# A change to a kernel

A Trainium2 kernel in Tile. Each change is traced through the code before it is run; then its result is given, and at the end why.

## The inputs

From the reference program:

~~~python
D_MODEL = 1024
BATCH = 1
SEQ = 1024
DEPTH = 2
N_HEADS = 8
N_KV_HEADS = 2
HEAD_DIM = 64
ATTN_WIDTH = N_HEADS * HEAD_DIM
KV_WIDTH = N_KV_HEADS * HEAD_DIM
WINDOW = 128
ROT_DIM = HEAD_DIM // 4
ROPE_THETA = 500000.0
HGRN_HEADS = 4
HGRN_HEAD_DIM = 128
HGRN_WIDTH = HGRN_HEADS * HGRN_HEAD_DIM
CHUNK = 64
NORM_EPS = 1e-6
MASK_VALUE = -1e30
SPLITS = (ATTN_WIDTH, KV_WIDTH, KV_WIDTH, ATTN_WIDTH,
          HGRN_WIDTH, HGRN_WIDTH, HGRN_WIDTH, HGRN_WIDTH,
          D_MODEL, D_MODEL)
IN_WIDTH = 2 * ATTN_WIDTH + 2 * KV_WIDTH + 4 * HGRN_WIDTH + 2 * D_MODEL
kernel_name = 'hybrid_swa_sink_hgrn2_gated_merge'
_drawn_inputs = setup_inputs
def setup_inputs(seed: int = 0) -> dict:
    key = jax.random.key(seed)
    ks = jax.random.split(key, 12)
    f32 = jnp.float32
    x = jax.random.normal(ks[0], (BATCH, SEQ, D_MODEL), f32)
    offsets = jax.random.randint(ks[1], (BATCH, 1), 0, 1024, dtype=jnp.int32)
    positions = (jnp.arange(SEQ, dtype=jnp.int32)[None, :] + offsets).astype(jnp.int32)
    norm_w = 1.0 + 0.02 * jax.random.normal(ks[2], (DEPTH, D_MODEL), f32)
    w_in = jax.random.normal(ks[3], (DEPTH, D_MODEL, IN_WIDTH), f32) * D_MODEL ** -0.5
    attn_sinks = 0.5 * jax.random.normal(ks[4], (DEPTH, N_HEADS), f32)
    hgrn_norm_w = 1.0 + 0.02 * jax.random.normal(ks[5], (DEPTH, HGRN_HEAD_DIM), f32)
    w_up_attn = jax.random.normal(ks[6], (DEPTH, ATTN_WIDTH, D_MODEL), f32) * ATTN_WIDTH ** -0.5
    w_up_hgrn = jax.random.normal(ks[7], (DEPTH, HGRN_WIDTH, D_MODEL), f32) * HGRN_WIDTH ** -0.5
    w_out = jax.random.normal(ks[8], (DEPTH, D_MODEL, D_MODEL), f32) * D_MODEL ** -0.5
    lb_logits = 0.1 * jax.random.normal(ks[9], (DEPTH, HGRN_WIDTH), f32)
    final_norm_w = 1.0 + 0.02 * jax.random.normal(ks[10], (D_MODEL,), f32)
    return {'x': x, 'positions': positions, 'norm_w': norm_w, 'w_in': w_in,
            'attn_sinks': attn_sinks, 'hgrn_norm_w': hgrn_norm_w, 'w_up_attn': w_up_attn,
            'w_up_hgrn': w_up_hgrn, 'w_out': w_out, 'lb_logits': lb_logits,
            'final_norm_w': final_norm_w}
def setup_inputs(seed=0):
    import zlib
    import numpy as np
    out = dict(_drawn_inputs(seed))
    spreads = {}
    factors = {'norm_w': 4.126,
     'attn_sinks': 27.08,
     'hgrn_norm_w': 6.191,
     'lb_logits': 8.0,
     'final_norm_w': 8.545}
    for name, (base, spread) in spreads.items():
        noise = np.random.default_rng([zlib.crc32(name.encode()), seed]).standard_normal(out[name].shape)
        drawn = base * np.exp(spread * noise) if base else spread * noise
        out[name] = __import__('jax').numpy.asarray(drawn.astype(out[name].dtype))
    for name, factor in factors.items():
        out[name] = (out[name] * factor).astype(out[name].dtype)
    return out
~~~

## The kernel

This version passes the check below. Parts that the changes do not touch are left out, as marked.

~~~python
import math
from contextlib import ExitStack
import numpy as np
import concourse.bass as bass
import concourse.tile as tile
from concourse import mybir
from concourse._compat import with_exitstack
F32 = mybir.dt.float32
F32R = mybir.dt.float32r
I32 = mybir.dt.int32
AF = mybir.ActivationFunctionType
ALU = mybir.AluOpType
AX = mybir.AxisListType
P = 128
T = 1024
D = 1024
DEPTH = 2
NB = T // P
KT = D // P
NH = 8
HD = 64
NHG = 4
EPS = 1e-6
THETA = 500000.0
HALF = 8
IN_W = 5376
OQ, OKV, OZ, OQH, OF, OI, OG, OGA, OGH = 0, 512, 768, 1280, 1792, 2304, 2816, 3328, 4352
NLEV = 7
NSLOT = 39
NPAIR = 15
AHEAD = (12, 11)
TURN = 9
GATE = (7, 8, 9, 10)
FILL = {14: 0, 15: 2, 16: 2, 19: 0, 21: 2, 24: 0}
@with_exitstack
def trunk_kernel(ctx, tc, x, positions, norm_w, w_in, attn_sinks, hgrn_norm_w, w_up_attn,
# ... lines 37 to 39 left out
    V, S, G, PE = nc.vector, nc.scalar, nc.gpsimd, nc.tensor
    cp = ctx.enter_context(tc.tile_pool(name="cp", bufs=1))
    wp = ctx.enter_context(tc.tile_pool(name="wp", bufs=2))
    sp = ctx.enter_context(tc.tile_pool(name="sp", bufs=NSLOT))
    ap_ = ctx.enter_context(tc.tile_pool(name="ap", bufs=2))
    st = ctx.enter_context(tc.tile_pool(name="st", bufs=3))
    hp = ctx.enter_context(tc.tile_pool(name="hp", bufs=4))
    dp = ctx.enter_context(tc.tile_pool(name="dp", bufs=1, space=bass.MemoryType.DRAM))
    pj = ctx.enter_context(tc.tile_pool(name="pj", bufs=3, space=bass.MemoryType.PSUM))
    ps = ctx.enter_context(tc.tile_pool(name="ps", bufs=5, space=bass.MemoryType.PSUM))
    def slot(shape, name, dt=F32):
        return sp.tile(shape, dt, tag="slot", name=name)
    def bank(shape, name):
        return ps.tile(shape, F32, tag="bank", name=name)
    def wait_too(ins, other):
        tc.add_manual_dep(ins.ins, other.ins.name,
                          mybir.DependencyInfo(mybir.DependencyClass.Sync, mybir.DependencyReason.DATA),
                          reason="together")
    def bcast_row(row, nm):
        t = slot([P, D], nm)
        nc.sync.dma_start(t, row.rearrange("(o d) -> o d", o=1).broadcast_to([P, D]))
        return t
# ... lines 62 to 66 left out
    junk = cp.tile([P, D], F32, name="junk")
    V.memset(junk[:, 0:1], 1.0)
    S.activation(junk[:, 0:1], junk[:, 0:1], AF.Sqrt)
    def load_x(b, L):
        xn = slot([P, D], f"x_{L}_{b}")
        nc.sync.dma_start(xn, (x[0] if L == 0 else xd)[b * P:(b + 1) * P])
        return xn
    def load_chunk(w, c0, nm, k=KT, wide=False):
        raw = slot([P, k, P], f"wr_{nm}") if wide else wp.tile([P, k, P], F32, tag="wraw", name=f"wr_{nm}", bufs=3)
        nc.sync.dma_start(raw, w[:, c0:c0 + P].rearrange("(k p) c -> p k c", p=P))
        return raw
    xns = [load_x(0, 0)]
    wt = cp.tile([P, KT], F32, name="wt")
    nc.sync.dma_start(wt, norm_w[0].rearrange("(k p) -> p k", p=P))
    xns.append(load_x(1, 0))
    ident = cp.tile([P, P], F32, name="ident")
# ... lines 83 to 86 left out
    wb = bcast_row(norm_w[0], "nw_0")
    raws += [load_chunk(w_in[0], (qkv[0][0], qkv[3][0], qkv[4][0], OGA)[j], f"p0_{j}", wide=j > 1) for j in range(2, 4)]
    xns += [load_x(b, 0) for b in range(2, NB)]
    xd = dp.tile([T, D], F32, name="xd")
    def rsqrt(ssum, n, scale, nm, root=False):
        ms = st.tile([P, NB], F32, tag="ms", name=f"ms_{nm}")[:, :n]
        V.tensor_scalar(out=ms, in0=ssum, scalar1=scale, scalar2=EPS, op0=ALU.mult, op1=ALU.add)
        y = st.tile([P, NB], F32, tag="y", name=f"y_{nm}")[:, :n]
        t = st.tile([P, NB], F32, tag="yt", name=f"yt_{nm}")[:, :n]
        if root:
            S.activation(t, ms, AF.Sqrt)
            V.reciprocal(y, t)
        else:
            yi = st.tile([P, NB], I32, tag="yi", name=f"yi_{nm}")[:, :n]
            V.tensor_scalar(out=yi, in0=ms.bitcast(I32), scalar1=1, scalar2=None, op0=ALU.logical_shift_right)
            V.tensor_scalar(out=y.bitcast(I32), in0=yi, scalar1=-1.0, scalar2=float(0x5F3759DF),
                            op0=ALU.mult, op1=ALU.add)
        for _ in range(1 if root else 3):
            V.tensor_tensor(out=t, in0=y, in1=y, op=ALU.mult)
            V.scalar_tensor_tensor(out=t, in0=t, scalar=-0.5, in1=ms, op0=ALU.mult, op1=ALU.mult)
            V.scalar_tensor_tensor(out=y, in0=t, scalar=1.5, in1=y, op0=ALU.add, op1=ALU.mult)
        return y
    def split_w(raw, nm, shape, eng=V):
        hi = wp.tile(shape, F32R, tag="whi", name=f"whi_{nm}")
        lo = wp.tile(shape, F32R, tag="wlo", name=f"wlo_{nm}")
        S.copy(hi, raw)
        eng.tensor_tensor(out=lo, in0=raw, in1=hi.bitcast(F32), op=ALU.subtract)
        return hi, lo
    def chunk(w, c0, nm, k=KT):
        return split_w(load_chunk(w, c0, nm, k), nm, [P, k, P])
    def proj3(acc, terms):
        n = len(terms)
        for i, (lh, ll, rh, rl) in enumerate(terms):
            PE.matmul(acc, lhsT=ll, rhs=rh, start=i == 0, stop=False)
            PE.matmul(acc, lhsT=lh, rhs=rl, start=False, stop=False)
            PE.matmul(acc, lhsT=lh, rhs=rh, start=False, stop=i == n - 1)
    class HT:
        def __init__(self, nm):
            self.hi = [[slot([P, 2, 512], f"hh_{nm}_{a}_{j}", F32R) for j in range(KT // 2)] for a in range(2)]
            self.lo = [[slot([P, 2, 512], f"hl_{nm}_{a}_{j}", F32R) for j in range(KT // 2)] for a in range(2)]
        def half(self, a, k):
            return self.hi[a][k // 2][:, k % 2], self.lo[a][k // 2][:, k % 2]
        def block(self, b, k):
            a, o = b // 4, (b % 4) * P
            h, l = self.half(a, k)
            return h[:, o:o + P], l[:, o:o + P]
    def norm_scale(xs, wb, nm):
        n = len(xs)
        ss = st.tile([P, NB], F32, tag="ss", name=f"ss_{nm}")[:, :n]
        for j in range(n):
            S.activation(junk, xs[j], AF.Square, accum_out=ss[:, j:j + 1])
        r = rsqrt(ss, n, 1.0 / D, nm)
        for j in range(n):
            V.scalar_tensor_tensor(out=xs[j], in0=xs[j], scalar=r[:, j:j + 1], in1=wb, op0=ALU.mult, op1=ALU.mult)
            yield xs[j]
    class Turned:
        def __init__(self, nm):
            self.t = [[slot([P, 2, 512], f"h32_{nm}_{a}_{j}") for j in range(KT // 2)] for a in range(2)]
    def norm_turn(ys, hT, hF, b0, nm):
        n = 0
        for b, y in enumerate(ys, b0):
            a, o = b // 4, (b % 4) * P
            n += 1
            for g in range(2):
                tp = bank([P, 4, P], f"tp_{nm}_{b}_{g}")
                for j in range(4):
                    k = 4 * g + j
                    PE.transpose(tp[:, j], y[:, k * P:(k + 1) * P], ident)
                for j in range(2):
                    S.copy(hF.t[a][2 * g + j][:, :, o:o + P], tp[:, 2 * j:2 * j + 2])
        a, o = b0 // 4, (b0 % 4) * P
        t = slice(o, o + n * P)
        for kp in range(KT // 2):
            S.copy(hT.hi[a][kp][:, :, t], hF.t[a][kp][:, :, t])
            V.tensor_tensor(out=hT.lo[a][kp][:, :, t], in0=hF.t[a][kp][:, :, t],
                            in1=hT.hi[a][kp][:, :, t].bitcast(F32), op=ALU.subtract)
    def combine(hF, parts, nm):
        for kp in range(2):
# ... lines 165 to 178 left out
    KS, TURNS = ((0, 1, 2, 3), (4, 5, 6, 7)), ((0, 2, 1, 3), (4, 6, 5, 7))
    def pair_first(wh, wl, hT, nm, groups, p1, res, ks=KS):
        for o, n in groups:
            acc = pj.tile([P, n], F32, tag="pj", name=f"pg_{nm}_{o}")
# ... lines 183 to 193 left out
    ORDERED = {V.engine, S.engine, PE.engine}
    def first_tokens(hT, hF, gate_half, first_chunk):
        for b in range(2):
            ss = st.tile([P, NB], F32, tag="ss", name=f"ss_n0_{b}")[:, :1]
# ... lines 198 to 201 left out
        whs = [wp.tile(shape, F32R, tag="whi", name=f"whi_p0_{j}") if j < 2 else
               slot(shape, f"wh_p0_{j}", F32R) for j in range(4)]
        wls = [wp.tile(shape, F32R, tag="wlo", name=f"wlo_p0_{j}") if j < 2 else
               slot(shape, f"wl_p0_{j}", F32R) for j in range(4)]
        def lower(j, eng):
            return eng.tensor_tensor(out=wls[j], in0=raws[j], in1=whs[j].bitcast(F32), op=ALU.subtract)
# ... lines 208 to 220 left out
        def start(j):
            its.append(gate_half(j, aw[j], [(0, 2 * P)], late, KS if j else TURNS))
        def store():
            late.pop(0)()
# ... lines 225 to 235 left out
        def turned(eng, *ks):
            for k in ks:
                dst, src, w = (hF.t[0][k // 2][:, k % 2, t], tps[k // 2][:, k % 2].rearrange("p b q -> p (b q)"),
                               wt[:, k:k + 1])
                if eng is S:
                    S.activation(dst, src, AF.Copy, scale=w)
                else:
                    V.tensor_scalar(out=dst, in0=src, scalar1=w, scalar2=None, op0=ALU.mult)
        sums = {b: st.tile([P, NB], F32, tag="ss", name=f"ss_n0_{b}")[:, :2] for b in (2, 4, 6)}
        def square(b):
            S.activation(junk, xns[b], AF.Square, accum_out=sums[b // 2 * 2][:, b % 2:b % 2 + 1])
        def weigh(b, r):
            for j in range(2):
                V.scalar_tensor_tensor(out=xns[b + j], in0=xns[b + j], scalar=r[:, j:j + 1], in1=wb, op0=ALU.mult,
                                       op1=ALU.mult)
# ... lines 251 to 274 left out
        for kp, src in enumerate(srcs):
# ... lines 276 to 278 left out
        def again(j):
            return gate_half(j, aw[j], [(2 * P, 2 * P)])
        def split_next(j):
            aw.append(first_chunk(0, j, True))
# ... lines 283 to 290 left out
        for kp, src in enumerate(srcs):
# ... lines 292 to 300 left out
    def pair(w, cols, parts, hT, nm, p1, use):
# ... lines 302 to 305 left out
        with ExitStack() as order:
# ... lines 307 to 316 left out
            h2 = wp.tile([P, 4, P], F32R, tag="whalf", name=f"wh_{nm}", bufs=1)
            l2 = wp.tile([P, 4, P], F32R, tag="wlalf", name=f"wl_{nm}", bufs=1)
            split = [S.copy(h2, a22).ins]
            split.append(V.tensor_tensor(out=l2, in0=a22, in1=h2.bitcast(F32), op=ALU.subtract).ins)
        prepared[:] = split
        def times(acc, wh, wl, rhs, start):
            for k in range(4):
                h, l = rhs(k)
                PE.matmul(acc, lhsT=wl[:, k], rhs=h, start=start and k == 0, stop=False, skip_group_check=not start)
                PE.matmul(acc, lhsT=wh[:, k], rhs=l, start=False, stop=False, skip_group_check=not start)
                PE.matmul(acc, lhsT=wh[:, k], rhs=h, start=False, stop=k == 3, skip_group_check=not start)
        def part(i):
            return lambda k: (parts[i][k // 2][0][:, k % 2], parts[i][k // 2][1][:, k % 2])
        def out(c):
            return hp.tile([P, 512], F32, tag="po", name=f"pq_{nm}_{c}")
        def add(out, in0, in1):
            V.tensor_tensor(out=out, in0=in0, in1=in1, op=ALU.add)
        def first(o, acc):
            if p1 is None:
                S.copy(o, acc)
            else:
                add(o, acc, p1)
        B = pj.tile([P, 512], F32, tag="pj", name=f"pb_{nm}")
        C = pj.tile([P, 512], F32, tag="pj", name=f"pc_{nm}")
        if p1 is None:
# ... lines 342 to 344 left out
            A = bank([P, 512], f"pa_{nm}")
# ... lines 346 to 372 left out
    def colsA(wh, wl, hT, nm, use, groups):
        for a, o, n in groups:
            acc = pj.tile([P, n], F32, tag="pj", name=f"pj_{nm}_{a}_{o}")
            terms = []
            for k in range(KT):
                h, l = hT.half(a, k)
                terms.append((wh[:, k], wl[:, k], h[:, o:o + n], l[:, o:o + n]))
            proj3(acc, terms)
            use(a, slice(o, o + n), slice(a * 512 + o, a * 512 + o + n), acc)
    H0, H1 = (0, 0, 512), (1, 0, 512)
    def projA(w, c0, hT, nm, use):
        wh, wl = chunk(w, c0, nm)
        colsA(wh, wl, hT, nm, use, [H0, H1])
    def split_slot(raw, nm, shape):
        hi = slot(shape, f"wh_{nm}", F32R)
        lo = slot(shape, f"wl_{nm}", F32R)
        S.copy(hi, raw)
        V.tensor_tensor(out=lo, in0=raw, in1=hi.bitcast(F32), op=ALU.subtract)
        return hi, lo
    def split_rows(w, c0, n, nm, first=0):
        g = 1024 // n
        res = {}
        for k in range(0, KT, g):
            raw = wp.tile([P, g, n], F32, tag="wraw", name=f"wr_{nm}_{k}", bufs=3)
            nc.sync.dma_start(raw, w[k * P:(k + g) * P, c0:c0 + n].rearrange("(k p) c -> p k c", p=P))
            hi, lo = (split_w if k < first else split_slot)(raw, f"{nm}_{k}", [P, g, n])
            for j in range(g):
                res[k + j] = (hi[:, j], lo[:, j])
        return res
    tabs = [dp.tile([P, T], F32, name=f"tabs_{i}") for i in range(2)]
    made = {}
    def constants():
        ones = cp.tile([P, 32], F32, name="ones")
        G.memset(ones, 1.0)
        side = cp.tile([P, P], F32, name="side")
        nc.sync.dma_start(side, c_side)
        upper = cp.tile([P, P], I32, name="upper")
        nc.sync.dma_start(upper, c_upper)
        never = cp.tile([P, 1], F32, name="never")
        G.memset(never, -1e30)
        mdiag = cp.tile([P, 32], F32, name="mdiag")
        nc.sync.dma_start(mdiag, c_diag)
        mlev = cp.tile([P, NLEV, 32], I32, name="mlev")
        nc.sync.dma_start(mlev, c_lev)
        freq = cp.tile([P, 1], F32, name="freq")
        nc.sync.dma_start(freq, c_freq)
        rows = P // HALF
        posi = cp.tile([P, T // rows], I32, name="posi")
        for f in range(HALF):
            nc.sync.dma_start(posi[f * rows:(f + 1) * rows], positions.rearrange("o (g e) -> (o g) e", g=rows))
        sink = cp.tile([P, DEPTH, NH], F32, name="sink")
        nc.sync.dma_start(sink, attn_sinks.rearrange("(o l) h -> o l h", o=1).broadcast_to([P, DEPTH, NH]))
        hnw = cp.tile([P, DEPTH], F32, name="hnw")
        nc.sync.dma_start(hnw, hgrn_norm_w.rearrange("l p -> p l"))
        lbl = cp.tile([P, DEPTH, NHG], F32, name="lbl")
# ... lines 428 to 430 left out
        lbm = cp.tile([P, NHG], F32, name="lbm")
        tc.keep_in_program_order(V.tensor_tensor(out=lbm, in0=lbl[:, 0], in1=lbl[:, 1], op=ALU.max))
        lbe = cp.tile([P, DEPTH, NHG], F32, name="lbe")
# ... lines 434 to 436 left out
        lbs = cp.tile([P, NHG], F32, name="lbs")
        V.tensor_tensor(out=lbs, in0=lbe[:, 0], in1=lbe[:, 1], op=ALU.add)
        V.reciprocal(lbs, lbs)
        lsm = cp.tile([P, DEPTH, NHG], F32, name="lsm")
        for l in range(DEPTH):
            V.tensor_tensor(out=lsm[:, l], in0=lbe[:, l], in1=lbs, op=ALU.mult)
        lb = cp.tile([P, DEPTH, NHG], F32, name="lb")
        V.tensor_tensor(out=lb[:, 0], in0=lsm[:, 0], in1=lsm[:, 0], op=ALU.subtract)
        lbc = cp.tile([P, NHG], F32, name="lbc")
        V.tensor_tensor(out=lbc, in0=lsm[:, 0], in1=lsm[:, 1], op=ALU.add)
        V.tensor_tensor(out=lb[:, 1], in0=lbc, in1=lsm[:, 0], op=ALU.subtract)
        oml = cp.tile([P, DEPTH, NHG], F32, name="oml")
        V.tensor_scalar(out=oml, in0=lb, scalar1=-1.0, scalar2=1.0, op0=ALU.mult, op1=ALU.add)
        made.update(lb=lb, oml=oml)
        yield
        for i in range(2):
            t = hp.tile([P, 512], F32, tag="po", name=f"tab_{i}")
# ... lines 454 to 457 left out
        posf = cp.tile(wide, F32, name="posf")
        tc.keep_in_program_order(V.tensor_copy(posf, posi))
        ang = cp.tile(wide, F32, name="ang")
        V.tensor_scalar(out=ang, in0=posf, scalar1=freq, scalar2=None, op0=ALU.mult)
        yield
        nrn = cp.tile(wide, F32, name="nrn")
        big = 1.5 * 2.0 ** 23
        V.tensor_scalar(out=nrn, in0=ang, scalar1=1.0 / (2.0 * math.pi), scalar2=None, op0=ALU.mult)
        V.tensor_scalar(out=nrn, in0=nrn, scalar1=big, scalar2=None, op0=ALU.add)
        V.tensor_scalar(out=nrn, in0=nrn, scalar1=-big, scalar2=None, op0=ALU.add)
# ... lines 468 to 478 left out
        V.tensor_scalar(out=ang, in0=ang, scalar1=3.1415925, scalar2=-3.1415925, op0=ALU.min, op1=ALU.max)
        sins = cp.tile(wide, F32, name="sins")
        S.activation(sins, ang, AF.Sin)
        S.activation(nrn, ang, AF.Sin, scale=0.5)
        V.tensor_tensor(out=nrn, in0=nrn, in1=nrn, op=ALU.mult)
        V.tensor_scalar(out=nrn, in0=nrn, scalar1=-2.0, scalar2=1.0, op0=ALU.mult, op1=ALU.add)
        V.tensor_scalar(out=ang, in0=sins, scalar1=-1.0, scalar2=None, op0=ALU.mult)
        yield
        for i, halves in enumerate(((nrn, nrn), (ang, sins))):
# ... lines 488 to 490 left out
            yield
    pairs = [tuple((qkv[j][0], j) for j in js) for js in ((0, 1), (3, 2), (4, 5))]
    pairs += [((OGA + m * P, m), (OGH + m * P, KT + m)) for m in range(KT)]
    pairs += [tuple((c + i * P, r + i) for i in (j, j + 1)) for c, r in ((OG, 2 * KT), (OZ, 0)) for j in (0, 2)]
    def first_chunk(L, m, slots):
        nm = f"p{L}_{m}"
        raw = load_chunk(w_in[L], pairs[m][0][0], nm)
        return split_slot(raw, nm, [P, KT, P]) if slots else split_w(raw, nm, [P, KT, P])
    consts = constants()
    for L in range(DEPTH):
        wi = w_in[L]
        gd = dp.tile([2 * D + 512, T], F32, name=f"gd_{L}")
        yd = [dp.tile([P, T], F32, name=f"yd_{L}_{j}") for j in range(6)]
        fqd = [[dp.tile([P, T], F32, name=f"fq_{L}_{h}_{i}") for i in range(3)] for h in range(NHG)]
        itd = dp.tile([T, 512], F32, name=f"it_{L}")
        zd, ad = (dp.tile([P, 4, T], F32, name=f"{n}d_{L}") for n in ("z", "a"))
        ksd = [[dp.tile([P, T], F32, name=f"ksd_{L}_{g}_{r}") for r in range(2)] for g in range(2)]
        qsd = [[dp.tile([P, T], F32, name=f"qsd_{L}_{j}_{r}") for r in range(2)] for j in range(4)]
        p1s = []
        def result(m, c, r, o, src, own=None):
            n = src.shape[1]
            eng = nc.gpsimd if L == 0 and len(p1s) < 6 else nc.scalar
            d = own if own is not None else hp.tile([P, n], F32, tag="po", name=f"pq_{L}_{m}_{c}_{o}")
            if m < 3:
                S.activation(d, src, AF.Copy, scale=qkv[r][1])
                eng.dma_start(yd[r][:, o:o + n], d)
            elif m < 11 or c >= OG:
                S.activation(d, src, AF.Sigmoid if r < 2 * KT else AF.Silu)
                eng.dma_start(gd[r * P:(r + 1) * P, o:o + n], d)
# ... lines 520 to 523 left out
        def gate_soon(m, w, groups):
            now = gate_half(m, w, groups)
            gate_rest()
            halves.append(now)
        def gate_rest(*more):
            for it in halves + list(more):
                next(it, None)
            halves.clear()
        def gate_half(m, w, groups, late=None, ks=KS):
# ... lines 533 to 536 left out
            def ready_one(o, n, acc):
                if late is None:
                    result(m, c, r, o, acc)
                else:
                    late.append(lambda: result(m, c, r, o, acc))
            it = pair_first(w[0], w[1], hT, f"{L}_{m}", groups, p1s[m], ready_one, ks)
            next(it)
            return it
        if L == 0:
            hT, hF = HT("0"), Turned("0")
            with tc.manual_schedule(engines=ORDERED):
                aw, half = first_tokens(hT, hF, gate_half, first_chunk)
            halves.append(half)
            aw.append(first_chunk(0, 6, False))
            gate_soon(4, aw[4], [(0, 512)])
            norm_turn(xns[4:6], hT, hF, 4, "n0_4")
            aw.append(first_chunk(0, 7, True))
            gate_soon(5, aw[5], [(0, 512)])
            norm_turn(xns[6:8], hT, hF, 6, "n0_6")
            ready = 6
        else:
            ys = list(norm_scale(xnl, wb, f"n{L}_1"))
            aw = early
            gate_soon(0, aw[0], [(0, 512)])
# ... lines 561 to 567 left out
        hd = [[dp.tile([P, 2, 512], F32, name=f"hd_{L}_{i}_{j}") for j in range(2)] for i in range(2)]
        for i, part in enumerate((hT.hi, hT.lo)):
            for j in range(2):
                nc.gpsimd.dma_start(hd[i][j], part[1][j].bitcast(F32))
        parts = [[], [], [], []]
        pieces = combine(hF, parts, f"{L}")
        ahead = AHEAD[L]
        for m in range(ready, ahead):
            if m + 2 < ahead and len(aw) == m + 2:
                aw.append(first_chunk(L, m + 2, m % 2 or m + 2 < 6 and L == 1))
            gate_soon(m, aw[m], [(0, 512)])
            next(pieces, None)
# ... lines 580 to 582 left out
        for _ in pieces:
            pass
        LO, HI = slice(0, HD), slice(HD, P)
# ... lines 586 to 590 left out
            def load(j):
                y = slot([P, T], f"y_{L}_{j}")
                nc.gpsimd.dma_start(y, yd[j])
                for r in range(2):
                    for i in range(2):
                        a = r * HD + i * HALF
                        b = r * HD + (1 - i) * HALF
                        nc.gpsimd.dma_start(o[a:a + HALF], yd[j][b:b + HALF])
                return y
# ... lines 600 to 628 left out
        for m in range(NPAIR):
            (c0, r0), (c1, r1) = pairs[m]
            def use(j, a, src, own):
                result(m, *pairs[m][j], a * 512, src, src if own else None)
                if m >= TURN:
                    next(turning, None)
# ... lines 635 to 637 left out
            if m == NPAIR - 2:
                vT, vn = slot([P, T], f"vT_{L}"), [slot([P, NB, P], f"vn_{L}")]
                nc.sync.dma_start(vT, yd[3])
        for g in range(2):
            tp = bank([P, 4, P], f"tv_{L}_{g}")
# ... lines 643 to 647 left out
        def put(h, i, t, acc, func, scale, bias=None):
            d = hp.tile([P, 512], F32, tag="po", name=f"fq_{L}_{h}_{i}_{t.start}")
            S.activation(d, acc, func, scale=scale)
            if bias is not None:
                S.activation(d, d, AF.Identity, scale=oml[:, L, h:h + 1], bias=bias)
            nc.scalar.dma_start(fqd[h][i][:, t], d)
        def forget(h, w, groups):
            def use(a, o, t, acc):
                put(h, 0, t, acc, AF.Sigmoid, 1.0, lb[:, L, h:h + 1])
                put(h, 1, t, acc, AF.Sigmoid, -1.0, 0.0)
            colsA(w[0], w[1], hT, f"f{L}_{h}", use, groups)
        def query(h, w, groups):
            def use(a, o, t, acc):
                put(h, 2, t, acc, AF.Silu, 1.0)
            colsA(w[0], w[1], hT, f"qh{L}_{h}", use, groups)
        def back(d, nm, queue):
            t = slot(list(d.shape), nm, F32R)
            queue.dma_start(t.bitcast(F32), d)
            return t
        for _ in turning:
            pass
        vd = slot([P, NB - 1, P], f"vd_{L}")
        V.tensor_tensor(out=vd, in0=vn[0][:, 1:], in1=vn[0][:, :NB - 1], op=ALU.subtract)
        ks, qs = [], []
        wis = split_rows(wi, OI, 512, f"i{L}", 4)
        for g in range(2):
# ... lines 674 to 676 left out
            if g == 0:
                for i, (part, nm) in enumerate(((hT.hi, "hi"), (hT.lo, "lo"))):
                    for j in range(2):
                        part[1][j] = back(hd[i][j], f"h{nm}_{L}_{j}", nc.sync)
        probs = {}
        def scores(b):
            nm = f"{L}_{b}"
            f = 0 if b else 1
            mx = st.tile([P, NH], F32, tag="mx", name=f"mx_{nm}")
            pr = slot([P, NH, P], f"pr_{nm}")
            qc = slice(b * P, (b + 1) * P)
            kc = slice((b - 1 + f) * P, (b + 1) * P)
            for g in range(2):
                scs = [bank([P, 2, 2, P], f"sc_{nm}_{g}_{r}") for r in range(2)]
# ... lines 691 to 705 left out
        def softmax(b):
            nm = f"{L}_{b}"
            pr, mx = probs[b]
            sm = st.tile([P, NH], F32, tag="sm", name=f"sm_{nm}")
            es = st.tile([P, NH], F32, tag="es", name=f"es_{nm}")
# ... lines 711 to 713 left out
            for h in range(NH):
                S.activation(pr[:, h], pr[:, h], AF.Exp, bias=mx[:, h:h + 1], accum_out=sm[:, h:h + 1])
            V.tensor_tensor(out=sm, in0=sm, in1=es, op=ALU.add)
            V.reciprocal(sm, sm)
            V.tensor_tensor(out=pr, in0=pr, in1=sm.unsqueeze(2).broadcast_to([P, NH, P]), op=ALU.mult)
        def turn(b):
# ... lines 720 to 733 left out
        def values(b):
            turned = [probs.pop(i) for i in (b - 1, b)]
            avs = [bank([P, 4, P], f"av_{L}_{i}") for i in (b - 1, b)]
            for i, av, pTs in zip((b - 1, b), avs, turned):
                values_of(i, av, pTs[:2], [t[2] for t in turned])
            for i, av in zip((b - 1, b), avs):
                d = hp.tile([P, 4, P], F32, tag="po", name=f"avo_{L}_{i}")
                S.copy(d, av)
                nc.scalar.dma_start(ad[:, :, i * P:(i + 1) * P], d)
        def values_of(b, av, pTs, owns):
            for g, pT in enumerate(pTs):
                for pt in ([0, 1] if b else [1]):
                    for r in range(2):
                        mm = PE.matmul(av[r * HD:(r + 1) * HD, 2 * g:2 * g + 2].rearrange("p h q -> p (h q)"),
                                  lhsT=(vd if b and pt else vn[0])[:, b - 1 if b else 0, g * HD:(g + 1) * HD],
                                  rhs=pT[:, pt, 2 * r:2 * r + 2].rearrange("p h q -> p (h q)"),
                                  start=pt == 0 or b == 0, stop=pt == 1)
                        for own in owns:
                            wait_too(mm, own)
        def before(u):
            if u > 3 and u % 2:
                turn(u - 5)
                turn(u - 4)
        def attend(u):
            if u > 3 and u % 2:
                values(u - 4)
            if 0 < u <= NB:
                scores(u - 1)
            if 1 < u <= NB + 1:
                softmax(u - 2)
        def value_part(b, kt):
            if b not in accs:
                accs[b] = pj.tile([P, 512], F32, tag="pj", name=f"pi_{L}_{b}")
            for k in kt:
                (lh, ll), (rh, rl) = hT.block(b, k), wis[k]
                PE.matmul(accs[b], lhsT=ll, rhs=rh, start=k == 0, stop=False, skip_group_check=True)
                PE.matmul(accs[b], lhsT=lh, rhs=rl, start=False, stop=False, skip_group_check=True)
                PE.matmul(accs[b], lhsT=lh, rhs=rh, start=False, stop=k == KT - 1, skip_group_check=True)
        accs = {}
        def value(b):
            for f in (range(3) if b == 0 else [b] if b > 2 else []):
                value_part(f, range(4))
            value_part(b, range(4, KT))
            acc = accs.pop(b)
            d = hp.tile([P, 512], F32, tag="po", name=f"it_{L}_{b}")
            S.copy(d, acc)
            nc.scalar.dma_start(itd[b * P:(b + 1) * P], d)
# ... lines 781 to 791 left out
        def up_load(w, m, nm):
            raw = wp.tile([P, 4, 2 * P], F32, tag="wraw", name=f"wr_{nm}", bufs=3)
            nc.sync.dma_start(raw, w[:, m * P:(m + 2) * P].rearrange("(k p) c -> p k c", p=P))
            return raw
        def up_chunk(w, m, nm):
            return split_w(up_load(w, m, nm), nm, [P, 4, 2 * P])
        def up(a, j, w, src, dst, nm, wait=False):
            for _ in up_parts(a, j, w, src, dst, nm, wait):
                pass
        def up_parts(a, j, w, src, dst, nm, wait=False):
            acc = pj.tile([P, 512], F32, tag="pj", name=f"pu_{nm}")
            c = slice(j * P, (j + 1) * P)
            for q in range(2):
                hi, lo = src[a][q]
# ... lines 806 to 816 left out
        def gate_in(c, a, nm):
            t = slot([P, 2, 512], nm)
            nc.sync.dma_start(t, gd[c * P:(c + 2) * P].rearrange("(j p) t -> p j t", p=P)[:, :, a * 512:(a + 1) * 512])
            return t
        u1 = []
        def up_attn(m, asp):
            w = up_chunk(w_up_attn[L], m, f"ua{L}_{m}")
            u1.append([slot([P, 2, 512], f"u1_{L}_{m}_{a}") for a in range(2)])
            for j in range(2):
                for a in range(2):
                    up(a, j, w, asp, u1[m // 2][a][:, j], f"ua{L}_{m + j}_{a}", True)
                    yield
# ... lines 829 to 834 left out
        def core(h):
# ... lines 836 to 838 left out
            for d, n in ((f1, 0), (R, 1), (Q, 2)):
                nc.sync.dma_start(d, fqd[h][n])
            gs = slot([P, T], f"gs_{nm}")
            def low(lv):
                for c in range(NB):
                    for q in range(4):
                        o = c * P + q * 32
                        PE.matmul(lv[q * 32:(q + 1) * 32, c], lhsT=R[:, o:o + 32], rhs=Q[:, o:o + 32],
                                  start=True, stop=True)
            tab = slot([P, T], f"tab_{nm}")
            acc = ap_.tile([P, NB, 32], F32, tag="acc", name=f"acc_{nm}", bufs=2)
            F = f1
            off = 0
            def grow_q(hh):
                n = T // (2 * hh)
                Fv = F[:, 0:2 * n].rearrange("p (n j) -> p n j", j=2)
                Qv = Q.rearrange("p (n j e) -> p n j e", j=2, e=hh)
                return [V.tensor_tensor(out=Qv[:, :, 1], in0=Qv[:, :, 1],
                                        in1=Fv[:, :, 0:1].broadcast_to([P, n, hh]), op=ALU.mult)]
            def grow_r(hh):
                nonlocal F, off
                n = T // (2 * hh)
                Fv = F[:, 0:2 * n].rearrange("p (n j) -> p n j", j=2)
                Rv = R.rearrange("p (n j e) -> p n j e", j=2, e=hh)
                grown = [V.tensor_tensor(out=Rv[:, :, 0], in0=Rv[:, :, 0],
                                         in1=Fv[:, :, 1:2].broadcast_to([P, n, hh]), op=ALU.mult)]
                Fn = acc.rearrange("p c t -> p (c t)") if hh == 2 else tab[:, off:off + n]
                last = V.tensor_tensor(out=Fn, in0=Fv[:, :, 0], in1=Fv[:, :, 1], op=ALU.mult)
                off += n if hh > 2 else 0
                F = Fn
                return grown + [last]
            def grow(hh):
                return grow_q(hh) + grow_r(hh)
# ... lines 872 to 888 left out
            for src, n, out in ((f1, 32, lvs[:, 0]), (None, 0, lvs[:, 1]), (gs, 32, near[:, :, 0:32]),
                                (pairs, 16, near[:, :, 32:48])):
                if src is None:
                    low(out)
                    continue
# ... lines 894 to 912 left out
            X = [u.rearrange("p a b -> p (a b)")[:, 0:768].rearrange("p (n e) -> p n e", e=48)
                 for u in (kn, gs.rearrange("p (a b) -> p a b", a=8))]
            Qh = [Q[:, u * 512:(u + 1) * 512].rearrange("p (n j e) -> p n j e", j=2, e=16) for u in range(2)]
            R8, Rl = junk, tab[:, 512:1024].rearrange("p (n e) -> p n e", e=32)
            Ql = [u[:, 768:1024].rearrange("p (n e) -> p n e", e=32) for u in (f1, gs)]
            for u in range(2):
# ... lines 919 to 935 left out
            F = later
# ... lines 937 to 982 left out
            it = gs.rearrange("p (c t) -> p c t", c=NB)
            nc.sync.dma_start(it, itd[:, h * P:(h + 1) * P].rearrange("(b p) c -> p b c", p=P))
            SS = R.rearrange("p (c t) -> p c t", c=NB)
            for g in range(2):
# ... lines 987 to 1000 left out
            so = st.tile([P, NB], F32, tag="so", name=f"so_{nm}")
            pos_ = []
            for g in range(2):
# ... lines 1004 to 1010 left out
                for c in range(4 * g, 4 * g + 4):
                    S.activation(kn[:, 0], ot[:, c], AF.Square, accum_out=so[:, c:c + 1])
            ro = rsqrt(so, NB, 1.0 / P, f"o{nm}")
            V.tensor_tensor(out=ot, in0=ot, in1=ro.unsqueeze(2).broadcast_to([P, NB, P]), op=ALU.mult)
            def finish_head(pin=False):
                gs = slot([P, T], f"gg_{nm}")
                nc.sync.dma_start(gs, gd[(2 * KT + h) * P:(2 * KT + h + 1) * P])
                for a in range(2):
                    if h % 2 == 0:
                        bt[a][h // 2] = slot([P, 2, 512], f"b_{L}_{a}_{h // 2}")
                    tp = bank([P, 4, P], f"tb_{nm}_{a}")
                    for j in range(4):
                        turn = PE.transpose(tp[:, j], ot[:, 4 * a + j], ident)
                        if pin and a + j == 0:
                            tc.keep_in_program_order(turn)
                    V.scalar_tensor_tensor(out=bt[a][h // 2][:, h % 2], in0=tp.rearrange("p j q -> p (j q)"),
# ... lines 1027 to 1032 left out
        def load_attn():
            a, j = divmod(len(gated), 2)
            zr, t = (slot([P, 2, 512], f"{n}r_{L}_{a}_{j}") for n in ("z", "a"))
            for d, src in ((zr, zd), (t, ad)):
                nc.sync.dma_start(d, src[:, 2 * j:2 * j + 2, a * 512:(a + 1) * 512])
            gated.append((zr, t))
        def gate_attn(asp):
            a = 0 if len(asp[0]) < 2 else 1
            j = len(asp[a])
            zr, t = gated[2 * a + j]
            tc.keep_in_program_order(V.tensor_tensor(out=t, in0=t, in1=zr, op=ALU.mult))
            asp[a].append(split_slot(t, f"a{L}_{a}_{j}", [P, 2, 512]))
# ... lines 1045 to 1061 left out
        fill = filling()
        heads, done = [core(h) for h in range(NHG)], 0
        for t in range(25):
            for h in range(NHG):
# ... lines 1066 to 1069 left out
            if t in (12, 17, 22):
                finish[done]()
                done += 1
        for _ in fill:
            pass
        finish[done](True)
        mg = [[], []]
        u2s = []
        last = L == DEPTH - 1
        def w_block(q, n):
            res = []
            for kp in (2 * q, 2 * q + 1):
                t = slot([P, 2, 512], f"wo_{L}_{n}_{kp}")
                nc.sync.dma_start(t, w_out[L][kp * 2 * P:(kp + 1) * 2 * P, n * 512:(n + 1) * 512]
                                  .rearrange("(k p) c -> p k c", p=P))
                res.append(t)
            return res
# ... lines 1087 to 1108 left out
        a11, a12, a21, a22 = mg[0][:2], mg[0][2:], mg[1][:2], mg[1][2:]
        b11, b12, b21, b22 = wo[0, 0], wo[0, 1], wo[1, 0], wo[1, 1]
        X = [pj.tile([P, 512], F32, tag="pj", name=f"px_{L}_{j}") for j in range(3)] + [bank([P, 512], f"px_{L}_3")]
        xns = []
        def sums(out, in0, in1, op):
            for o, i0, i1 in zip(out, in0, in1):
                V.tensor_tensor(out=o, in0=i0, in1=i1, op=op)
        def split_a(a, nm):
            return [split_slot(t, f"m{L}_{nm}_{i}", [P, 2, 512]) for i, t in enumerate(a)]
        def product(acc, a, w, nm, start, by_block=False, first=None):
            ws = []
            for kp in range(2):
                ws.append(w[kp] if by_block else split_w(w[kp], f"o{L}_{nm}_{kp}", [P, 2, 512]))
                for j in [] if by_block else range(4):
                    times(acc[j], a[kp], ws[kp], j, start, kp)
            for j in range(4) if by_block else []:
                first(j)
                for kp in range(2):
                    times(acc[j], a[kp], ws[kp], j, start, kp)
                yield j
        def times(acc, a, w, j, start, kp):
            for i in range(2):
                lh, ll = a[0][:, i, j * P:(j + 1) * P], a[1][:, i, j * P:(j + 1) * P]
                PE.matmul(acc, lhsT=ll, rhs=w[0][:, i], start=start and kp + i == 0, stop=False,
                          skip_group_check=not start)
                PE.matmul(acc, lhsT=lh, rhs=w[1][:, i], start=False, stop=False, skip_group_check=not start)
                PE.matmul(acc, lhsT=lh, rhs=w[0][:, i], start=False, stop=kp + i == 2, skip_group_check=not start)
        def run(*args):
            for _ in product(*args):
                pass
        ssq, weighed = {}, []
        def add(acc, a, n, done=False, js=range(4)):
            for j in js:
                b = 4 * a + j
                xn = xns[b][:, n * 512:(n + 1) * 512]
                V.tensor_tensor(out=xn, in0=acc[j], in1=xn, op=ALU.add)
                if last and done:
                    if b not in ssq:
                        ssq[b] = st.tile([P, 2], F32, tag="fs", name=f"fs_{b}", bufs=8)
                    S.activation(junk[:, n * 512:(n + 1) * 512], xn, AF.Square, accum_out=ssq[b][:, n:n + 1])
        def finish_block(b):
            V.tensor_tensor(out=ssq[b][:, 0:1], in0=ssq[b][:, 0:1], in1=ssq[b][:, 1:2], op=ALU.add)
            r = rsqrt(ssq[b][:, 0:1], 1, 1.0 / D, f"fin_{b}", True)
            for n in range(2):
                c = slice(n * 512, (n + 1) * 512)
                if n and b in weighed:
                    S.activation(xns[b][:, c], xns[b][:, c], AF.Copy, scale=r)
                else:
                    V.scalar_tensor_tensor(out=xns[b][:, c], in0=xns[b][:, c], scalar=r, in1=wb[:, c],
                                           op0=ALU.mult, op1=ALU.mult)
                nc.sync.dma_start(out[0, b * P:(b + 1) * P, c], xns[b][:, c])
        m11 = split_a(a11, "11")
        run(X, m11, b11, "1", True)
        xns += [load_x(b, L) for b in range(4)]
        m12 = split_a(a12, "12")
        Y = [bank([P, 512], f"py_{L}_{j}_0") for j in range(4)]
        run(Y, m12, b21, "2", True)
        sums(a21, a21, a22, ALU.add)
        sums(a11, a21, a11, ALU.subtract)
        sums(b11, b12, b11, ALU.subtract)
        t2 = [slot([P, 2, 512], f"t2_{L}_{i}") for i in range(2)]
        sums(t2, b22, b11, ALU.subtract)
        add(X, 0, 0)
        m = split_a(a11, "s2")
        run(X, m, t2, "6", False)
        sums(a12, a12, a11, ALU.subtract)
        add(Y, 0, 0, True)
        xns += [load_x(b, L) for b in range(4, NB)]
        m = split_a(a21, "s1")
        Y = [bank([P, 512], f"py_{L}_{j}_1") for j in range(4)]
        run(Y, m, b11, "5", True)
        add(X, 0, 1)
        if last:
            wb = bcast_row(final_norm_w, "fnw")
        else:
            wb = bcast_row(norm_w[L + 1], f"nw_{L + 1}")
            hT, hF, early = HT(f"{L + 1}"), Turned(f"{L + 1}"), []
        m = split_a(a12, "s4")
        add(Y, 1, 1)
        run(Y, m, b22, "3", False)
        sums(b12, b22, b12, ALU.subtract)
        sums(a11, a22, a11, ALU.subtract)
        m = split_a(a11, "s3")
        run(X, m, b12, "7", False)
        sums(b21, b21, t2, ALU.subtract)
        m22 = split_a(a22, "22")
        w4 = split_a(b21, "t4")
        add(Y, 0, 1, True)
        if not last:
            early.append(first_chunk(L + 1, 0, True))
            for b in range(4):
                nc.sync.dma_start(xd[b * P:(b + 1) * P], xns[b])
            norm_turn(norm_scale(xns[:4], wb, f"n{L + 1}_0"), hT, hF, 0, f"n{L + 1}_0")
        if last:
            for b in range(4):
                finish_block(b)
        for j in product(X, m22, w4, "4", False, True, lambda j: add(X, 1, 1, True, [j])):
            add(X, 1, 0, True, [j])
            if last:
                finish_block(4 + j)
            else:
                nc.gpsimd.dma_start(xd[(4 + j) * P:(5 + j) * P], xns[4 + j])
        if not last:
            early += [first_chunk(L + 1, j, True) for j in (1, 2)]
            xnl = xns[4:]
def _constants():
    p = np.arange(P)
    side = (p[:, None] <= p[None, :]).astype(np.float32)
    upper = (p[None, :] > p[:, None]).astype(np.int32)
    s, t = (p % 32)[:, None], np.arange(32)[None, :]
    diag = (s == t).astype(np.float32)
    lev = [(s // (2 * h) == t // (2 * h)) & (s % (2 * h) < h) & (t % (2 * h) >= h) for h in (1, 2, 4, 8, 16)]
    lev = lev[:1] + [lev[1] & (s % 4 == i) for i in range(2)] + lev[2:4] + [lev[4] & (s // 8 % 2 == i) for i in range(2)]
    lev = np.stack(lev, axis=1).astype(np.int32)
    freq = np.power(np.float32(THETA), -np.arange(HALF, dtype=np.float32) * np.float32(2.0 / 16)).astype(np.float32)
    return {"c_ident": np.eye(P, dtype=np.float32), "c_side": side, "c_upper": upper, "c_diag": diag, "c_lev": lev,
            "c_freq": np.repeat(freq, P // HALF)[:, None].copy()}
_INS = ["x", "positions", "norm_w", "w_in", "attn_sinks", "hgrn_norm_w", "w_up_attn", "w_up_hgrn",
        "w_out", "lb_logits", "final_norm_w"]
_OUTS = [((1, T, D), "float32")]
def kernel(**inputs):
# ... lines 1230 to 1235 left out
    for name, a in given.items():
        a = np.ascontiguousarray(a)
        arrays[f"in_{name}_dram"] = a
        args.append(nc.dram_tensor(f"in_{name}_dram", a.shape, mybir.dt.from_np(a.dtype), kind="ExternalInput").ap())
    for i, (shape, dtype) in enumerate(_OUTS):
        dt = mybir.dt.from_np(np.dtype(dtype))
        args.append(nc.dram_tensor(f"out_{i}_dram", shape, dt, kind="ExternalOutput").ap())
    with tile.TileContext(nc) as tc:
        trunk_kernel(tc, *args)
    r = _run(nc, [arrays], core_ids=[0])
    return r.results[0]["out_0_dram"]
~~~

## The check

Each version is built for the chip and then run in the instruction-level simulator with its race detector on. The run must end, and the outputs must be finite and agree with the reference within bounds. A version can fail by a data race, a semaphore race, a deadlock, NaN or inf, wrong values, a read of memory that it has not written, or a refusal by the build. The simulator fills memory that was never written with NaN and refuses most reads of bytes that still belong to an earlier tile. Tile gives a tile its slot at its first write; tiles of one tag take their slots in the order in which the code first writes them, while other ready work may be reordered; a deadlock over slots is found when the kernel is built.

## Change 1, to the kernel above

~~~diff
--- before.py
+++ after.py
@@ -1136,27 +1136,95 @@
         def run(*args):
             for _ in product(*args):
                 pass
-        ssq, weighed = {}, []
-        def add(acc, a, n, done=False, js=range(4)):
+        if last:
+            fs = st.tile([P, 3, NB], F32, tag="fs", name="fs", bufs=1)
+            fm, ft, fy = (st.tile([P, NB], F32, tag=f"f{n}", name=f"f{n}", bufs=1) for n in "mty")
+        def add(acc, a, n, js=range(4), c=None, part=None):
             for j in js:
                 b = 4 * a + j
-                xn = xns[b][:, n * 512:(n + 1) * 512]
-                V.tensor_tensor(out=xn, in0=acc[j], in1=xn, op=ALU.add)
-                if last and done:
-                    if b not in ssq:
-                        ssq[b] = st.tile([P, 2], F32, tag="fs", name=f"fs_{b}", bufs=8)
-                    S.activation(junk[:, n * 512:(n + 1) * 512], xn, AF.Square, accum_out=ssq[b][:, n:n + 1])
-        def finish_block(b):
-            V.tensor_tensor(out=ssq[b][:, 0:1], in0=ssq[b][:, 0:1], in1=ssq[b][:, 1:2], op=ALU.add)
-            r = rsqrt(ssq[b][:, 0:1], 1, 1.0 / D, f"fin_{b}", True)
-            for n in range(2):
-                c = slice(n * 512, (n + 1) * 512)
-                if n and b in weighed:
-                    S.activation(xns[b][:, c], xns[b][:, c], AF.Copy, scale=r)
-                else:
-                    V.scalar_tensor_tensor(out=xns[b][:, c], in0=xns[b][:, c], scalar=r, in1=wb[:, c],
-                                           op0=ALU.mult, op1=ALU.mult)
-                nc.sync.dma_start(out[0, b * P:(b + 1) * P, c], xns[b][:, c])
+                o, k = c or (0, 512)
+                xn = xns[b][:, n * 512 + o:n * 512 + o + k]
+                V.tensor_tensor(out=xn, in0=acc[j][:, o:o + k], in1=xn, op=ALU.add)
+                if part is not None:
+                    S.activation(junk[:, n * 512 + o:n * 512 + o + k], xn, AF.Square, scale=D ** -0.5,
+                                 accum_out=fs[:, part, b:b + 1])
+        def mean(b, i, j):
+            V.scalar_tensor_tensor(out=fm[:, b], in0=fs[:, i, b], scalar=EPS, in1=fs[:, j, b], op0=ALU.add,
+                                   op1=ALU.add)
+        def square_root(b):
+            S.activation(ft[:, b], fm[:, b], AF.Sqrt)
+        def root(b, n):
+            V.reciprocal(fy[:, b], ft[:, b])
+            if n == 1:
+                V.tensor_scalar(out=ft[:, b], in0=fm[:, b], scalar1=fy[:, b], scalar2=fy[:, b], op0=ALU.mult,
+                                op1=ALU.mult)
+            else:
+                V.tensor_tensor(out=ft[:, b], in0=fy[:, b], in1=fy[:, b], op=ALU.mult)
+                V.tensor_tensor(out=ft[:, b], in0=ft[:, b], in1=fm[:, b], op=ALU.mult)
+            V.scalar_tensor_tensor(out=fy[:, b], in0=ft[:, b], scalar=-3.0, in1=fy[:, b], op0=ALU.add, op1=ALU.mult)
+        def piece(b, n):
+            c = slice(n * 512, (n + 1) * 512)
+            return xns[b][:, c], wb[:, c], out[0, b * P:(b + 1) * P, c]
+        def scaled(b, n):
+            t, w, d = piece(b, n)
+            V.scalar_tensor_tensor(out=t, in0=t, scalar=fy[:, b:b + 1], in1=w, op0=ALU.mult, op1=ALU.mult)
+            nc.sync.dma_start(d, t)
+        def weigh(b, n):
+            t, w, _ = piece(b, n)
+            V.tensor_tensor(out=t, in0=t, in1=w, op=ALU.mult)
+        def scaled_weighed(b, n):
+            t, _, d = piece(b, n)
+            S.activation(t, t, AF.Copy, scale=fy[:, b:b + 1])
+            nc.sync.dma_start(d, t)
+        def end():
+            one = [slice(b, b + 1) for b in range(NB)]
+            add(Y, 0, 1, part=1)
+            w4 = split_a(b21, "t4")
+            mean(slice(0, 4), 0, 1)
+            square_root(slice(0, 4))
+            root(slice(0, 4), 4)
+            for j in range(4):
+                scaled(j, 0)
+                add(X, 1, 1, [j], part=1)
+                scaled(j, 1)
+            weigh(4, 1)
+            def last_product(j, o, n):
+                for kp in range(2):
+                    times(X[j][:, o:o + n], m22[kp], [t[:, :, o:o + n] for t in w4[kp]], j, False, kp)
+            last_product(0, 0, 512)
+            add(X, 1, 0, [0], part=0)
+            weigh(5, 1)
+            mean(one[4], 0, 1)
+            square_root(one[4])
+            last_product(1, 0, 512)
+            add(X, 1, 0, [1], part=0)
+            root(one[4], 1)
+            scaled(4, 0)
+            scaled_weighed(4, 1)
+            weigh(6, 1)
+            mean(one[5], 0, 1)
+            square_root(one[5])
+            last_product(2, 0, 512)
+            add(X, 1, 0, [2], part=0)
+            root(one[5], 1)
+            scaled(5, 0)
+            scaled_weighed(5, 1)
+            weigh(7, 1)
+            mean(one[6], 0, 1)
+            square_root(one[6])
+            last_product(3, 0, 256)
+            add(X, 1, 0, [3], (0, 256), part=0)
+            root(one[6], 1)
+            V.tensor_tensor(out=fs[:, 1, one[7]], in0=fs[:, 0, one[7]], in1=fs[:, 1, one[7]], op=ALU.add)
+            last_product(3, 256, 256)
+            add(X, 1, 0, [3], (256, 256), part=2)
+            scaled(6, 0)
+            mean(one[7], 1, 2)
+            square_root(one[7])
+            scaled_weighed(6, 1)
+            root(one[7], 1)
+            scaled_weighed(7, 1)
+            scaled(7, 0)
         m11 = split_a(a11, "11")
         run(X, m11, b11, "1", True)
         xns += [load_x(b, L) for b in range(4)]
@@ -1172,7 +1240,7 @@
         m = split_a(a11, "s2")
         run(X, m, t2, "6", False)
         sums(a12, a12, a11, ALU.subtract)
-        add(Y, 0, 0, True)
+        add(Y, 0, 0, part=0 if last else None)
         xns += [load_x(b, L) for b in range(4, NB)]
         m = split_a(a21, "s1")
         Y = [bank([P, 512], f"py_{L}_{j}_1") for j in range(4)]
@@ -1180,6 +1248,9 @@
         add(X, 0, 1)
         if last:
             wb = bcast_row(final_norm_w, "fnw")
+            G.memset(fm, 1.0)
+            S.activation(fm, fm, AF.Sqrt)
+            S.activation(wb, wb, AF.Copy, scale=-0.5)
         else:
             wb = bcast_row(norm_w[L + 1], f"nw_{L + 1}")
             hT, hF, early = HT(f"{L + 1}"), Turned(f"{L + 1}"), []
@@ -1192,23 +1263,19 @@
         run(X, m, b12, "7", False)
         sums(b21, b21, t2, ALU.subtract)
         m22 = split_a(a22, "22")
-        w4 = split_a(b21, "t4")
-        add(Y, 0, 1, True)
-        if not last:
+        if last:
+            with tc.manual_schedule(engines=ORDERED):
+                end()
+        else:
+            w4 = split_a(b21, "t4")
+            add(Y, 0, 1)
             early.append(first_chunk(L + 1, 0, True))
             for b in range(4):
                 nc.sync.dma_start(xd[b * P:(b + 1) * P], xns[b])
             norm_turn(norm_scale(xns[:4], wb, f"n{L + 1}_0"), hT, hF, 0, f"n{L + 1}_0")
-        if last:
-            for b in range(4):
-                finish_block(b)
-        for j in product(X, m22, w4, "4", False, True, lambda j: add(X, 1, 1, True, [j])):
-            add(X, 1, 0, True, [j])
-            if last:
-                finish_block(4 + j)
-            else:
+            for j in product(X, m22, w4, "4", False, True, lambda j: add(X, 1, 1, [j])):
+                add(X, 1, 0, [j])
                 nc.gpsimd.dma_start(xd[(4 + j) * P:(5 + j) * P], xns[4 + j])
-        if not last:
             early += [first_chunk(L + 1, j, True) for j in (1, 2)]
             xnl = xns[4:]
 def _constants():
~~~

### Trace

1. Hunks in order.
   - Hunk 1 removes `ssq`, `weighed` and `finish_block`. For the last layer it adds `st` tiles `fs` [P,3,8] and `fm`, `ft`, `fy` [P,8], each with bufs=1.
   - The same hunk gives `add` the arguments `js`, `c`, `part`, and adds `mean`, `square_root`, `root`, `piece`, `scaled`, `weigh`, `scaled_weighed` and `end`.
   - Hunk 2 changes `add(Y, 0, 0, True)` to `part=0 if last else None`.
   - Hunk 3 adds `G.memset(fm, 1.0)`, a Sqrt over `fm`, and an in-place scale of `wb` by -0.5.
   - Hunk 4 runs `end()` under `tc.manual_schedule` for the last layer; the other layer keeps split, add, `norm_turn` and product.

2. Does every call of `add` bind correctly? `add(X, 0, 0)`, `add(X, 0, 1)` and `add(Y, 1, 1)` use three positionals, so `js` is range(4) and `part` is None. `add(X, 1, 1, [j], part=1)` and `add(X, 1, 0, [3], (0, 256), part=0)` place the list in `js` and the tuple in `c`. In layer 0, `lambda j: add(X, 1, 1, [j])` binds the same way. At L=0 `fs` is unbound, but `part` is None on all of its calls, so it is never reached.

3. Are all bytes of `fs` that are read written first?
   - Blocks 0..3: part 0 comes from `add(Y, 0, 0, part=0)` and part 1 from `add(Y, 0, 1, part=1)`. Then `mean(slice(0, 4), 0, 1)` reads [P,4] of each.
   - Blocks 4..7: part 1 comes from the j loop with b = 4+j. Part 0 of 4, 5 and 6 comes from `add(X, 1, 0, [0..2], part=0)` before each `mean(one[b], 0, 1)`.
   - Block 7: part 0 comes from columns 0..255 and part 2 from 256..511. The line `out=fs[:, 1, one[7]]` adds parts 0 and 1, and `mean(one[7], 1, 2)` adds part 2.
   - Part 2 of the other blocks is never written and never read. Each accumulator column is written once, as in the old form, so no running sum across instructions is needed.

4. Are the sums taken on final values? The removed code marked `done` at (Y,0,0), (Y,0,1), (X,1,1) and (X,1,0). The new `part` arguments sit at exactly these four, and the block 7 split covers 0..255 and 256..511. `add(X, 0, 0)`, `add(X, 0, 1)` and `add(Y, 1, 1)` remain partial adds without a sum.

5. Does the arithmetic match? Square with `scale=D ** -0.5` = 1/32 gives x²/1024, so the two or three parts sum to the mean, and `scalar=EPS` enters once per block. With y = 1/sqrt(m), `root` forms ft = m·y² and fy = (ft - 3)·y. One Newton step is y(1.5 - 0.5·m·y²) = -0.5·y(m·y² - 3), so fy is -2r. `wb` is multiplied by -0.5 once, and t·fy·wb = t·r·w. The accuracy is that of the old `root=True` path: Sqrt, reciprocal, one step. Both branches of `root` compute the same quantity.

6. Is each output piece weighted exactly once and stored? Blocks 0..3 take `scaled(j, 0)` and `scaled(j, 1)`. Blocks 4..7 take `scaled(b, 0)` for the first half, and `weigh(b, 1)` followed by `scaled_weighed(b, 1)` for the second. Each `weigh(b, 1)` stands after the loop that did `add(X, 1, 1, [j], part=1)`. Its in-place write could meet ScalarE's square still reading that half; these are accesses to one tile in program order, and Tile records that write-after-read. All 16 stores appear, each after its scale.

7. The halved last product: could PE write X[3] while VectorE reads it? `last_product(3, 0, 256)` writes columns 0..255, `add(..., (0, 256), part=0)` reads them, then `last_product(3, 256, 256)` writes the same 2 KiB bank. The Trainium skill's PSUM page says a TensorE write against a VectorE read in one bank and quadrant collides even at disjoint columns. Tile serialises same-bank pairs of two engines within a tensor, so the second half waits for the read. That costs time only.

8. Does accumulation survive the split? The matmuls carry `start=False`, so no bits are cleared. By the skill's PSUM rule, a matmul without the first flag adds where the bit is set, column by column; product "1" with start=True and full 512 columns set them, and X[3] owns its bank. `skip_group_check=not start` is True. Shapes: `t[:, :, o:o + n]` is [P,2,256], `w[0][:, i]` is [P,256], output [P,256].

9. Operand legality. `tensor_scalar` with two pointer scalars passes `fy` twice, both fp32 [P,1], matching the skill's same-dtype rule for VectorE. `root(slice(0, 4), 4)` takes the tensor branch, where [P,4] could not be a scalar. Each VectorE instruction has at most one PSUM input. `S.activation(t, t, AF.Copy, scale=fy[:, b:b + 1])` has the form `turned` already uses. `G.memset(fm, 1.0)` is in SBUF. All tiles start at partition 0, so the different-quadrant hang does not arise.

10. The warm-up on `fm`: memset writes all 8 columns, then Sqrt works in place, then `mean` overwrites. Every column read by `square_root` was written by `mean` for that slice. The `wb` scale follows the broadcast DMA and precedes every use in `scaled` and `weigh`, all tracked on one tile.

11. Slots and ordering: can the manual schedule deadlock? The only slot tiles inside `end` are the four of `split_a(b21, "t4")`, which had the same place in the tag's order before; `add` allocates no slot now. Their space frees when earlier readers finish, and those are written before `end`. Inside, each dependence points to an earlier line: mean after both squares, scale after root, product after `add(X, 1, 1, ...)`. In-order V, S and PE queues therefore have no cycle. The output DMAs on `nc.sync` lie outside `ORDERED`. Y and X[3] still take five `bank` tiles, X[0..2] the three `pj`.

12. Space and names: `fs` needs 96 bytes and the three others 32 each, against the removed eight small `fs` buffers, so growth is none or negligible. `w4` is local to `end` and captured by `last_product`; in the other branch it is the outer name. `times` is the later definition with six arguments, which the call matches. Lines 1087 to 1108 are left out, but precede the removed definitions.

13. Weighing: no fault was found. The riskiest new access is the PE write to columns 256..511 of X[3] beside VectorE's read of 0..255, closed by Tile's same-bank serialisation across the program order `add(X, 1, 0, [3], (0, 256), part=0)` then `last_product(3, 256, 256)`. A smaller risk is the pinned order around slot release. The forecast is a pass.

Verdict before the run: it passes the check (chance of passing: 88 in 100).

### Result

The version passed the check.

## Why change 1 passed

A near version read memory that it had not written, or went out of bounds:

~~~text
RuntimeError: Attempt to read data for sbuf tensor fm_11870 (id: 1321) accessed memory that's uninitialized
~~~

From that version to this one:

~~~diff
--- before.py
+++ after.py
@@ -1249,4 +1249,5 @@
         if last:
             wb = bcast_row(final_norm_w, "fnw")
+            G.memset(fm, 1.0)
             S.activation(fm, fm, AF.Sqrt)
             S.activation(wb, wb, AF.Copy, scale=-0.5)
~~~

The easiest place to break was the early `S.activation(fm, fm, AF.Sqrt)`. It reads all of `fm` ([P, 8]) before any real value is in it, because `mean` writes `fm` only inside `end()`, which the code reaches later. Its result is discarded; the likely purpose is to have the Sqrt table active early, since the Trainium skill's ScalarE page charges about 2.7 µs for a switch to a different set.

`G.memset(fm, 1.0)` closes the gap. It writes every column of the whole tile just before the Sqrt, and Tile orders the two through their shared tile. Afterwards each `mean` overwrites its own columns before the matching `square_root` and `root` read them, so the 1.0 values never reach an output.

The near version differs only by the absence of that line, and its message names the same tile: "sbuf tensor fm_11870 … accessed memory that's uninitialized". The deciding rule is the simulator's, as the check and the message show: an activation's read of float bytes never written, like this Sqrt's, is refused, even if the value is thrown away. That the missing memset would leave a chip's outputs right follows from the later overwrites; not run.

The trace in hindsight. The forecast was right. Step 10 decided it: the memset writes all 8 columns, the Sqrt follows in place, and `mean` later overwrites them. The trace ranked the halved X[3] product as the riskiest access and did not single out the memset, though it did trace it. No step misjudged the outcome, but two phrases are wrong as written: step 1 lists `js` among what `add` is given, though `add` had it before, and step 3's "written once" holds only for the `accum_out` writes, since `out=fs[:, 1, one[7]]` writes block 7's part 1 a second time. Rechecked: 16 stores, 96 and 32 bytes, four split tiles, five banks, and the -2r factor cancelled by -0.5. The pass settles the doubts on manual-schedule order and slots in step 11 and on operand legality in step 9 for the build and simulator only. Step 12 rested in part on left-out lines. The chip's behaviour in the halved bank is not run.

To carry over. When a change adds a warm-up instruction that works in place on a tile filled only later, check that an earlier line writes every byte it reads, even though the result is discarded.
